# A change to a kernel

A Trainium2 kernel in raw Bass. Each change is traced through the code before it is run; then its result is given, and at the end why.

## The inputs

From the reference program:

~~~python
D_MODEL = 1024
BATCH = 1
SEQ = 256
DEPTH = 1
SB_WIDTH = D_MODEL // 2
SB_HEAD_DIM = 64
SB_HEADS = SB_WIDTH // SB_HEAD_DIM
SB_BLOCK = 128
HGRN_WIDTH = D_MODEL // 2
HGRN_HEAD_DIM = 128
HGRN_HEADS = HGRN_WIDTH // HGRN_HEAD_DIM
HGRN_CHUNK = 64
N_EXPERTS = 32
TOP_K = 4
D_FF = D_MODEL
SWIGLU_ALPHA = 1.702
SWIGLU_LIMIT = 7.0
EXPERT_BLOCK = 128
DEEPNORM_ALPHA = (2 * DEPTH) ** 0.25
DEEPNORM_BETA = (8 * DEPTH) ** -0.25
LN_EPS = 1e-5
RMS_EPS = 1e-6
IN_SPLITS = (SB_WIDTH, SB_WIDTH, SB_WIDTH, HGRN_WIDTH, HGRN_WIDTH, HGRN_WIDTH, HGRN_WIDTH, D_MODEL, D_MODEL)
IN_WIDTH = sum(IN_SPLITS)
D_CONV = D_MODEL
CONV_A_WIDTH = 3
EXPAND = 2
D_INNER = EXPAND * D_MODEL
HEAD_DIM = 64
N_HEADS = D_INNER // HEAD_DIM
N_GROUPS = 4
D_STATE = 128
SSD_CONV_WIDTH = 4
CHUNK = 128
D_XBC = D_INNER + 2 * N_GROUPS * D_STATE
D_FF_2 = 2816
FFN_CONV_WIDTH = 3
N_IN = 2 * D_MODEL + 3 * D_CONV + D_INNER + D_XBC + N_HEADS
EPS = 1e-5
DT_MIN = 1e-3
DT_MAX = 1e-1
def setup_inputs(seed=0):
    out = dict(first_inputs(seed))
    for name, value in second_inputs(seed + 1).items():
        if name != "x":
            out[name + "_2"] = value
    return out
def setup_inputs(seed=0):
    import zlib
    import numpy as np
    out = dict(_drawn_inputs(seed))
    spreads = {}
    factors = {'hgrn_lb_logits': 8.0,
     'hgrn_norm_g': 4.742,
     'router_b': 4.801,
     'expert_b_up': 8.0,
     'expert_b_down': 8.0,
     'ssd_conv_b_2': 4.252,
     'd_skip_2': 8.0,
     'ssd_norm_w_2': 5.812,
     'norm_ffn_w_2': 4.445,
     'ffn_conv_b_2': 6.36,
     'final_norm_w_2': 2.781}
    for name, (base, spread) in spreads.items():
        noise = np.random.default_rng([zlib.crc32(name.encode()), seed]).standard_normal(out[name].shape)
        drawn = base * np.exp(spread * noise) if base else spread * noise
        out[name] = __import__('jax').numpy.asarray(drawn.astype(out[name].dtype))
    for name, factor in factors.items():
        out[name] = (out[name] * factor).astype(out[name].dtype)
    return out
~~~

## The kernel

This version passes the check below. Parts that the changes do not touch are left out, as marked.

~~~python
from collections import namedtuple
from contextlib import ExitStack
import numpy as np
import concourse.bass as bass
from concourse import mybir
from concourse.alu_op_type import AluOpType as ALU
FP32 = mybir.dt.float32
F32R = mybir.dt.float32r
INT32 = mybir.dt.int32
ACT = mybir.ActivationFunctionType
LOG_EXP = "natural_log_exp_and_others"
AX = mybir.AxisListType
P = 128
T = 256
TT = T // P
D = 1024
KD = D // P
COLS = 256
RING = 3
SB_HEADS, SB_DIM = 8, 64
# ... lines 21 to 26 stand in the diff
NEG = -1.0e30
HALVES = [64, 32, 16, 8, 4, 2, 1]
SHARED = ["identity", "strict_upper", "causal", "strict_lower", "ones", "mean512", "stack_iota"]
# ... lines 30 to 51 left out
class Count:
    def __init__(self, eng, sem):
        self.eng, self.sem, self.n = eng, sem, 0
# ... lines 55 to 58 left out
    def wait(self, n=None):
        self.eng.wait_ge(self.sem, self.n if n is None else n)
class Stream:
    def __init__(self, s, sem, name, w_hi, w_lo):
        self.s, self.w_hi, self.w_lo = s, w_hi, w_lo
        self.full = s.raw_full[name]
        self.hi_done = sem(f"{name}_hi_done")
        self.lo_done = sem(f"{name}_lo_done")
        self.gemm_done = sem(f"{name}_gemm_done")
    def load(self, sp, q, s, src, kt, cols):
        n = 3 * q + s
        if not (isinstance(q, int) and q == 0):
            sp.wait_ge(self.lo_done, n - 2)
        dst = self.s.raw[:, s, 0:kt * cols].rearrange("p (k n) -> p k n", k=kt)
        sp.dma_start(dst, src).then_inc(self.full[s], 16)
    def hi(self, act, q, s, size, gemms=None):
        act.wait_ge(self.full[s], 16 * (q + 1))
        if gemms is not None:
            act.wait_ge(self.gemm_done, gemms)
        act.activation(self.w_hi[:, s, 0:size], self.s.raw[:, s, 0:size], ACT.Copy).then_inc(self.hi_done, 1)
    def lo(self, dve, q, s, size):
        dve.wait_ge(self.hi_done, 3 * q + s + 1)
        dve.tensor_tensor(self.w_lo[:, s, 0:size], self.s.raw[:, s, 0:size],
                          self.w_hi[:, s, 0:size].bitcast(FP32), ALU.subtract).then_inc(self.lo_done, 1)
# ... lines 83 to 88 stand in the diff
    pe.matmul(out, lhsT=ah, rhs=bl, start=False, stop=False, skip_group_check=shared)
    return pe.matmul(out, lhsT=al, rhs=bh, start=False, stop=stop, skip_group_check=shared)
def features_out(pe, bank, w, x, j, kt, first=True, last=True, wait_k=None):
    shared = not (first and last)
    for t in range(2):
        for k in range(kt):
# ... lines 95 to 97 left out
            m = product3(pe, bank[:, t * T:(t + 1) * T], (w[0][:, k, c], w[1][:, k, c]),
                         (x[0][:, k, :], x[1][:, k, :]), first and k == 0 and (t == 0 or not shared), last and k == kt - 1, shared)
# ... lines 100 to 107 left out
def rows_out(pe, banks, w, kt, x_of, first, last, tile_done, unit_done, shared=False):
    for t in range(TT):
        c = slice(t * P, (t + 1) * P)
        for k in range(kt):
            m = product3(pe, banks[t][:, :], (x_of(0, k)[:, c], x_of(1, k)[:, c]), (w[0][:, k, :], w[1][:, k, :]),
                         first and k == 0, last and k == kt - 1, shared)
        if last and t == 0:
            m.then_inc(tile_done, 1)
    m.then_inc(unit_done, 1)
class LayerNorm:
    def __init__(self, dve, own, h, stats, mv, var_ready, rstd_ready, g, b, h_ready):
        self.dve, self.own, self.h, self.stats, self.mv = dve, own, h, stats, mv
        self.var_ready, self.rstd_ready, self.g, self.b, self.h_ready = var_ready, rstd_ready, g, b, h_ready
# ... lines 121 to 138 left out
def inverse_root(act, own, dst, tmp, src, scale, bias, signal):
    own.add(act.activation(tmp, src, ACT.Ln, scale=scale, bias=bias))
    own.wait()
    act.activation(dst, tmp, ACT.Exp, scale=-0.5).then_inc(signal, 1)
def mixer1(nc, A, s, out_dbg=None):
    with ExitStack() as ctx:
        def sb(name, shape, dt=FP32):
            return ctx.enter_context(nc.sbuf_tensor(name, shape, dt))
        sems = []
        def sem(name):
            sems.append(nc.alloc_semaphore(name))
            return sems[-1]
        sb_hi, sb_lo = sb("sb_hi", [P, 4, T], F32R), sb("sb_lo", [P, 4, T], F32R)
# ... lines 152 to 164 stand in the diff
        half_g = sb("half_hgrn_norm", [P, HG_HEADS])
        gates = sb("gates", [P, 2 * KD, T])
# ... lines 167 to 179 left out
        spl = scratch[:, 3584:5120].rearrange("p (h b t) -> p h b t", h=4, b=3)
        spl_flat = scratch[:, 3584:5120]
        E = scratch[:, 0:1024]
        Q = scratch[:, 1024:2048]
        K = scratch[:, 2048:3072]
        tmp = scratch[:, 3072:4096]
        score = scratch[:, 4096:5632].rearrange("p (h b t) -> p h b t", h=4, b=3)
        def heads(ap):
            return ap.rearrange("p (h t) -> p h t", h=4)
        E4, Q4, K4, tmp4 = heads(E), heads(Q), heads(K), heads(tmp)
        flat = lambda t: t[:, :, :].rearrange("p h t -> p (h t)")
# ... lines 191 to 197 stand in the diff
        con_loaded, con1_loaded, small_loaded, ln_loaded = sem("con_loaded"), sem("con1_loaded"), sem("small_loaded"), sem("ln_loaded")
        rows_zero, rows_loaded, cols_ready = sem("rows_zero"), sem("rows_loaded"), sem("cols_ready")
# ... lines 200 to 206 left out
        o_mm, o_copy, o_square, ms_mm, rstd_ready, o_gated, hg_hi_done, hg_done = (sem(n) for n in (
            "o_mm", "o_copy", "o_square", "ms_mm", "rstd_ready", "o_gated", "hg_hi_done", "hg_done"))
# ... lines 209 to 219 left out
        NW = len(order)
        NB_UNITS, NO_UNITS = 4, 4
        bank_of_unit = list(range(NW)) + [NW + 2 * i for i in range(NB_UNITS)] + [NW + 8 + i for i in range(NO_UNITS)]
        gemms_after = [b + 1 for b in range(NW)] + [NW + 2 * i + 2 for i in range(NB_UNITS)] + [NW + 8 + i + 1 for i in range(NO_UNITS)]
        N_UNITS = NW + NB_UNITS + NO_UNITS
# ... lines 225 to 227 left out
                pe.wait_ge(evacuated[b % 2], b // 2)
        half_unit = lambda i: slice(i * KD * COLS // 2, (i + 1) * KD * COLS // 2)
# ... lines 230 to 239 stand in the diff
                sp.dma_start(s.h[:, t, :], A["x"][0, t * P:t * P + P, :]).then_inc(x_loaded[t], 16)
# ... lines 241 to 274 stand in the diff
            pool.dma_start(con1[:, :, :], A["constants"][:, len(SHARED) * P:].rearrange("p (n c) -> p n c", c=P)).then_inc(con1_loaded, 16)
            pool.dma_start(s.dskip[0:16, :], A["d_skip_2"][0].rearrange("(j c) -> j c", c=2)).then_inc(small_loaded, 16)
            pool.dma_start(rw[:, :, :], A["router_w"][0].rearrange("(k p) n -> p k n", p=P)).then_inc(small_loaded, 16)
            pool.dma_start(rb[:, :], A["router_b"][0].partition_broadcast(P)).then_inc(small_loaded, 16)
            pool.wait_ge(rows_zero, 1)
            for name, (tile, r, n) in s.row_map.items():
                src = A[name]
                src = src[0] if name != "hgrn_lb_logits" else src
                if len(src.shape) == 2:
                    src = src.rearrange("a (n c) -> (a n) c", c=P)
                else:
                    src = src.rearrange("(n c) -> n c", c=P)
                pool.dma_start(s.rows[r:r + n, tile, :], src).then_inc(rows_loaded, 16)
            b_up = A["expert_b_up"][0].rearrange("e (c n) -> (e c) n", n=512)
            pool.dma_start(s.bias_rows[:, :], b_up).then_inc(bias_loaded, 16)
            pool.dma_start(s.b_down[:, :], A["expert_b_down"][0]).then_inc(bias_loaded, 16)
# ... lines 291 to 299 left out
        def scalar(act):
            own = Count(act, act_own)
            for c in range(4):
                act.wait_ge(tr_done, c + 1)
# ... lines 304 to 310 stand in the diff
                act.wait_ge(st.gemm_done, gemms_after[n])
                act.activation(dst, s.bank[n % 2][:, :], func, scale=scale).then_inc(evacuated[n % 2], 1)
# ... lines 313 to 315 left out
            def z_copy(g):
                for h in range(4):
# ... lines 318 to 320 left out
                    act.activation(z[:, h, :, :].rearrange("p b t -> p (b t)"), s.bank[2 + h][:, 0:384], ACT.Copy).then_inc(z_out, 1)
# ... lines 322 to 334 left out
            def sb_out(g):
                act.wait_ge(pv_mm, g + 1)
                act.activation(pair(sb_hi, g), s.bank[6 + g][:, :], ACT.Copy).then_inc(sb_hi_done, 1)
# ... lines 338 to 347 left out
            act.activation(s.cols[:, 0:3, :].rearrange("p a t -> p (a t)"), s.bank[6][:, 0:384], ACT.Copy).then_inc(cols_ready, 1)
# ... lines 349 to 357 left out
            for c in range(2):
                act.wait_ge(st.gemm_done, 9 + c)
# ... lines 360 to 366 left out
            for n in range(12, NW):
# ... lines 368 to 371 left out
                if j == 1:
                    act.wait_ge(lv_mm, 1)
                    act.activation(score[:, :, 1, :], s.bank[2][:, :].rearrange("p (h t) -> p h t", h=4), ACT.Copy).then_inc(cross_out, 1)
                evac(n, pair(hg, n - 12) if n < 14 else pair(gates, n - 14), ACT.Tanh, 0.5)
            for c in range(2):
                act.wait_ge(o_mm, c + 1)
                act.activation(pair(Q4, c), s.bank[6 + c][:, :], ACT.Copy).then_inc(o_copy, 1)
# ... lines 379 to 387 left out
            for h in range(4):
                act.activation(hg_hi[:, h, :], Q4[:, h, :], ACT.Copy, scale=half_g[:, h:h + 1]).then_inc(hg_hi_done, 1)
            act.wait_ge(bias_mm, 1)
            for gk in range(4):
                act.activation(s.bias_t[:, :, gk, :], s.bank[4][:, P * gk:P * gk + P].rearrange("p (e c) -> p e c", c=4), ACT.Copy).then_inc(bias_ready, 1)
            split_hi(act, NW + 4)
            for c in range(4):
                act.wait_ge(hgr_out, c + 1)
                act.activation(pair(x_hi, c), pair(gates, c), ACT.Copy, scale=0.5).then_inc(merged_hi, 1)
# ... lines 397 to 401 left out
            for t in range(TT):
                act.wait_ge(var_ready, t + 1)
                inverse_root(act, own, mv[:, t, 3:4], mv[:, t, 2:3], mv[:, t, 1:2], 1.0, s.eps_ln, ln_rstd)
                for c in range(2 * t, 2 * t + 2):
                    act.wait_ge(ht_mm, c + 1)
                    act.activation(hT[:, 4 * (c % 2):4 * (c % 2) + 4, P * t:P * t + P],
                                   s.bank[HT_BANK[c]][:, :].rearrange("p (k t) -> p k t", k=4), ACT.Copy).then_inc(ht_out, 1)
# ... lines 409 to 411 left out
        def vector(dve):
# ... lines 413 to 422 left out
            for c in range(4):
                dve.wait_ge(tr_hi, c + 1)
                sl = slice(2 * c, 2 * c + 2)
                dve.tensor_tensor(x_lo[:, sl, :].rearrange("p a t -> p (a t)"), s.bank[2 + c][:, :],
# ... lines 427 to 433 stand in the diff
            diag = lambda name: C(name).unsqueeze(1).unsqueeze(1).to_broadcast([P, 4, 2, P])
            def softplus(g):
# ... lines 436 to 444 left out
            def low(dst, bank, hi, ready, signal):
                dve.wait_ge(ready[0], ready[1])
                dve.tensor_tensor(dst, bank, hi.bitcast(FP32), ALU.subtract).then_inc(signal, 1)
# ... lines 448 to 467 left out
            dve.tensor_tensor(lb[:, 1, :], l1, lb[:, 4, :], ALU.subtract).then_inc(cols_ready, 1)
# ... lines 469 to 498 left out
            def exponent_args(j):
                if j == 0:
                    last = hb[:, :, P - 1:P].to_broadcast([P, 4, P])
                    dve.tensor_tensor(E4[:, :, 0:P], last, hb[:, :, 0:P], ALU.subtract).then_inc(e_args, 1)
                    dve.tensor_copy(E4[:, :, P:T], hb[:, :, P:T]).then_inc(e_args, 1)
                else:
# ... lines 505 to 507 left out
                    dve.tensor_tensor(e0, ref, b0, ALU.subtract).then_inc(e_args, 1)
                    dve.tensor_tensor(e1, b1, ref, ALU.subtract).then_inc(e_args, 1)
# ... lines 510 to 514 left out
            for j in range(10):
# ... lines 516 to 537 left out
                if 2 <= j:
# ... lines 539 to 544 left out
                    for c in range(2):
                        src = s.bank[(2 if m % 2 else 4) + c][:, :].rearrange("p (b t) -> p b t", b=4)
# ... lines 547 to 553 left out
                        else:
                            dst = tmp[:, 512 * c:512 * c + 512].rearrange("p (b t) -> p b t", b=4)
# ... lines 556 to 594 left out
            dve.wait_ge(st.gemm_done, NW + 10)
# ... lines 596 to 625 left out
            def first_slots(t):
# ... lines 627 to 630 left out
                dve.tensor_scalar(s.onehot[:, t, :], C("stack_iota")[:, SLOTS:P], s.slot[:, t, 0:1], None, op0=ALU.is_equal).then_inc(s.first_onehot, 1)
            dve.wait_ge(out_first, 2)
            centred_rows(0)
            dve.wait_ge(st.gemm_done, NW + 12)
# ... lines 635 to 662 left out
            step(dve.tensor_scalar(s.n_steps[0:1, 2:3], cnt[0:1, 15:16], float(N_EXPERTS - ROUND), float(EXPERT_UNITS), op0=ALU.add, op1=ALU.mult))
            step(dve.tensor_scalar(s.n_steps[0:1, 1:2], cnt[0:1, 15:16], float(N_EXPERTS), 1.0 / ROUND, op0=ALU.add, op1=ALU.mult))
            dve.wait_ge(g_ready, 2)
            own.wait()
        def tensor(pe):
            pe.wait_ge(identity_loaded, 16)
            for t in range(TT):
                pe.wait_ge(x_loaded[t], 16)
                for k in range(KD):
                    c, i = k // 2, 2 * (k % 2) + t
                    m = pe.transpose(s.bank[2 + c][:, P * i:P * i + P], s.h[:, t, k * P:k * P + P], C("identity"))
# ... lines 674 to 680 stand in the diff
                    m = tokens_out(pe, s.bank[n % 2], st_w, None, KD, lambda part, k: (x_hi, x_lo)[part][:, k, :])
                else:
                    m = features_out(pe, s.bank[n % 2], st_w, (x_hi, x_lo), 0, KD)
                m.then_inc(st.gemm_done, 1)
# ... lines 685 to 720 left out
            def first_gemm():
                hi, lo = st.w(0, KD, COLS)
                for t in range(TT):
                    c, out = slice(t * P, t * P + P), s.bank[0][:, T * t:T * t + T]
                    for w, x in ((hi, x_hi), (hi, x_lo), (lo, x_hi)):
                        for k in range(KD):
                            if t == 0 and w is hi and x is x_hi:
                                pe.wait_ge(tr_hi, k // 2 + 1)
                                if k % 4 == 0:
                                    pe.wait_ge((first_hi, st.hi_done)[k // 4], 1)
                            if t == 0 and w is hi and x is x_lo:
                                pe.wait_ge(tr_free, k // 2 + 1)
                            if t == 0 and w is lo and k % 4 == 0:
                                pe.wait_ge((first_lo, st.lo_done)[k // 4], 1)
                            m = pe.matmul(out, lhsT=w[:, k, c], rhs=x[:, k, :], start=(w is hi and x is x_hi and k == 0), stop=(w is lo and k == KD - 1))
                m.then_inc(st.gemm_done, 1)
# ... lines 737 to 788 left out
            for n in range(12, NW):
                gemm(n)
                if n - 12 < 9:
# ... lines 792 to 798 stand in the diff
                    b = NW + 2 * u + j
                    wait_bank(pe, b)
                    features_out(pe, s.bank[b % 2], w, x, j, 4).then_inc(st.gemm_done, 1)
# ... lines 802 to 805 left out
            for h in range(4):
# ... lines 807 to 810 left out
                if h % 2:
                    m.then_inc(o_mm, 1)
# ... lines 813 to 826 left out
            pe.wait_ge(hg_done, 4)
            branch(2)
            branch(3)
            def merged_part(part, k):
                if part == 0:
                    pe.wait_ge(merged_done, k // 2 + 1)
                return (x_hi, x_lo)[part][:, k, :]
            for u in range(NO_UNITS):
                n, c, kh = NW + NB_UNITS + u, u // 2, u % 2
                pe.wait_ge(st.lo_done, n + 1)
# ... lines 837 to 843 stand in the diff
                for i in range(n):
                    pe.matmul(s.bank[bank][:, 0:256], lhsT=C("identity"), rhs=s.con[:, 1:3, :].rearrange("p n c -> p (n c)"), start=True, stop=True)
# ... lines 846 to 865 left out
            m0, m1 = rt[:, 0, 1, :], rt[:, 1, 1, :]
# ... lines 867 to 872 left out
            pe.matmul(s.bank[1][:, 64:64 + N_EXPERTS], lhsT=C("strict_upper"), rhs=m1, start=False, stop=True).then_inc(pos_mm, 1)
            pe.matmul(s.bank[3][:, 0:N_EXPERTS], lhsT=C("ones"), rhs=m1, start=False, stop=True).then_inc(pos_mm, 1)
# ... lines 875 to 877 left out
def experts(nc, A, s):
    UNITS = EXPERT_UNITS
    DVE_STEPS = 5 + 2 * 2
    with ExitStack() as ctx:
        def sb(name, shape, dt=FP32):
            return ctx.enter_context(nc.sbuf_tensor(name, shape, dt))
        sems = []
        def sem(name):
            sems.append(nc.alloc_semaphore(name))
            return sems[-1]
        sb("late_units_place", [P, PLACES - 4, KD * 512])
        bias_t = s.bias_t
        places, full, load = s.expert_places, s.expert_full, s.load_expert_unit
# ... lines 891 to 905 left out
        rows_out, gather_turned, scaled_ready = sem("rows_out"), sem("gather_turned"), sem("scaled_ready")
# ... lines 907 to 909 left out
        iota = C("stack_iota")[:, SLOTS:P]
        ACC = 4
        U, TB = (s.bank[0], s.bank[1]), (s.bank[2], s.bank[3])
        rows = (slice(0, SLOTS), slice(SLOTS, P))
        GATE_STEP = 1
        def n_steps(eng):
            return eng.value_load(s.n_steps[0:1, 0:1], min_val=N_EXPERTS, max_val=PASSES * N_EXPERTS)
        def n_rounds(eng):
# ... lines 918 to 925 stand in the diff
            def reload(q, j):
                sp.wait_ge(unit_mm, q * (ROUND * UNITS) + (ROUND * UNITS + j + 1))
                load(sp, PLACES + j, (q * ROUND + (ROUND + (PLACES + j) // UNITS)) % N_EXPERTS)
            with sp.Fori(0, rounds - 2) as q:
                for j in range(ROUND * UNITS):
                    reload(q, j)
            released = sp.value_load(s.n_steps[0:1, 2:3], min_val=(N_EXPERTS - ROUND) * UNITS, max_val=(PASSES * N_EXPERTS - ROUND) * UNITS)
            for j in range(PLACES, ROUND * UNITS):
                sp.wait_ge(unit_mm, released + (j - PLACES + 1))
                load(sp, j, N_EXPERTS - ROUND + j // UNITS)
            sp.dma_start(ln_gb[:, 0, :], A["ln2_g"][0].partition_broadcast(P)).then_inc(ln_loaded, 16)
            sp.dma_start(ln_gb[:, 1, :], A["ln2_b"][0].partition_broadcast(P)).then_inc(ln_loaded, 16)
# ... lines 938 to 944 left out
        def act_rows_copy(act, i):
            act.wait_ge(gather_mm, i + 1)
            act.activation(g_rows[:, :], TB[0][:, :], ACT.Copy).then_inc(rows_out, 1)
        def act_gather_copy(act, i):
            act.wait_ge(gather_turned, i + 1)
            act.activation(xg[:, :, :].rearrange("p (c q) n -> p q c n", c=2), TB[0][:, :].rearrange("p (q c n) -> p q c n", q=4, c=2),
                           ACT.Copy).then_inc(gather_out, 1)
        def act_step(act, i):
            act.wait_ge(first_mm, i + 1)
            act.activation(up_rows[:, 0, :], U[0][:, :], ACT.Copy).then_inc(up_out, 1)
            act.wait_ge(unit_mm, i * UNITS + 4)
            act.activation(up_rows[:, 1, :], U[1][:, :], ACT.Copy).then_inc(up_out, 1)
# ... lines 957 to 960 left out
            if isinstance(i, int) and i == GATE_STEP:
                act.wait_ge(gate_mm, 1)
                act.activation(s.gate_t[:, :], U[1][0:N_EXPERTS, 0:T], ACT.Copy).then_inc(gate_out, 1)
            act.wait_ge(scatter_mm, i + 1)
            act.activation(scatter[:, :], TB[1][:, 0:T], ACT.Copy).then_inc(scatter_out, 1)
            act_gather_copy(act, i + 1)
            act.wait_ge(unit_mm, i * UNITS + 6)
            act.activation(y_rows[:, :], U[0][:, :], ACT.Copy, scale=0.5).then_inc(y_out, 1)
# ... lines 969 to 983 left out
        def vector_steps(dve, steps):
# ... lines 985 to 1004 left out
            def step(i):
# ... lines 1006 to 1008 left out
                for b in range(2):
                    both = pre[:, b, :, :, :]
                    dve.wait_ge(turned, i * 2 + b + 1)
                    dve.tensor_tensor(both.rearrange("p g k n -> p (g k) n").rearrange("p a (h n) -> p a h n", h=2),
                                      TB[b][:, :].rearrange("p (a h n) -> p a h n", a=4, h=2),
                                      bias_now[:, :, 2 * b:2 * b + 2].unsqueeze(3).to_broadcast([P, 4, 2, SLOTS]), ALU.add).then_inc(bank_t_read, 1)
# ... lines 1015 to 1051 left out
        def tensor_steps(pe, first):
# ... lines 1053 to 1062 left out
            def turn_gather(i):
                pe.wait_ge(rows_out, i + 1)
                for q in range(4):
                    first = 256 * (q // 2) + q % 2
                    m = pe.transpose(TB[0][:, P * q:P * q + P], g_rows[:, first:256 * (q // 2) + 256:2], C("identity"))
# ... lines 1068 to 1072 left out
            def scatter_rows(t):
                for c in range(2):
# ... lines 1075 to 1085 stand in the diff
                        m = pe.matmul(U[b][rows[half], :], lhsT=xg[:, 2 * u + a, :], rhs=w[:, a, 512 * c:512 * c + 512],
                                      start=(first and a == 0), stop=(last and a == 1))
                return m
            def turn(b):
# ... lines 1090 to 1097 stand in the diff
                            m = pe.matmul(U[0][rows[c], :], lhsT=act_t[:, b, g, half, :], rhs=w[:, half, g, 512 * c:512 * c + 512],
                                          start=(b + half + g == 0), stop=(b + half + g == 3))
                m.then_inc(unit_mm, 1)
# ... lines 1101 to 1114 left out
            def step(q, r):
                known = isinstance(q, int)
                i = q * ROUND + r
                j = UNITS * r
                pe.wait_ge(gather_out, i + 1)
# ... lines 1120 to 1135 stand in the diff
                turn(1)
                pe.wait_ge(bank_t_read, i * 2 + 1)
# ... lines 1138 to 1149 left out
                turn_scatter()
                turn_gather(i + 1)
# ... lines 1152 to 1158 stand in the diff
                for r in range(ROUND):
                    step(0, r)
            else:
                n = n_steps(pe)
                with pe.Fori(1, n_rounds(pe)) as q:
                    for r in range(ROUND):
# ... lines 1165 to 1174 left out
def mixer2(nc, A, s):
    XBC_TAPS, A_TAPS, N_HEADS, N_GROUPS = 4, 3, 32, 4
    with ExitStack() as ctx:
        def sb(name, shape, dt=FP32):
            return ctx.enter_context(nc.sbuf_tensor(name, shape, dt))
        sems = []
        def sem(name):
            sems.append(nc.alloc_semaphore(name))
            return sems[-1]
# ... lines 1184 to 1187 left out
        with nc.sbuf_tensor("w_dt_hi", [P, KD, N_HEADS], F32R) as w_dt_hi, nc.sbuf_tensor("w_dt_lo", [P, KD, N_HEADS], F32R) as w_dt_lo:
# ... lines 1189 to 1209 left out
        st = s.back
# ... lines 1211 to 1226 left out
        cols = [2048 + COLS * c for c in range(12)] + [7168 + COLS * c for c in range(12)] + [COLS * c for c in range(4)]
# ... lines 1228 to 1230 left out
        S_OUT = [(c, kh) for kh in range(2) for c in range(4)]
        O_OUT = [(c, kh) for c in range(2) for kh in range(2)]
        N_UNITS = 56
# ... lines 1234 to 1248 left out
        def sync(sp):
            w_in = A["w_in_2"][0].rearrange("(k p) n -> p k n", p=P)
            def unit(n):
# ... lines 1252 to 1255 left out
                if n < 52:
                    cb, kh = S_OUT[n - 44]
                    return A["w_s_out_2"][0].rearrange("(a k p) n -> a p k n", p=P, k=KD)[kh, :, :, COLS * cb:COLS * cb + COLS]
                c, kh = O_OUT[n - 52]
# ... lines 1260 to 1291 left out
        def scalar(act):
# ... lines 1293 to 1362 left out
            def group_hi(g):
# ... lines 1364 to 1366 left out
                dst = ya_hi if g < 2 else u_hi
# ... lines 1368 to 1408 left out
        def vector(dve):
# ... lines 1410 to 1469 left out
            def masked_cb(g):
                dve.wait_ge(cb_mm, g + 1)
                dve.wait_ge(cb_mm, 4)
                src, dst = s.bank[3 + g], cbm[:, g, :]
# ... lines 1474 to 1497 left out
            for n in range(24, 44):
                if n == 24:
                    ya_low(3)
                if n == 25:
# ... lines 1502 to 1504 left out
                    lo = slice(N_HEADS, 2 * N_HEADS)
# ... lines 1506 to 1554 left out
        def tensor(pe):
# ... lines 1556 to 1652 left out
            for n in range(44, 48):
# ... lines 1654 to 1657 left out
                unit(n, ya, last=False)
            pe.wait_ge(y_done, 16)
            for n in range(48, 52):
                unit(n, u, first=False)
            def merged_part(part, k):
                if part == 0:
                    pe.wait_ge(merged_done, k // 2 + 1)
                return ya[part][:, k, :]
# ... lines 1666 to 1672 stand in the diff
    D_FF, TAPS = 2816, 3
    KF = D_FF // P
    UP_UNITS, DOWN_K = 2 * D_FF // COLS, (4, 4, 4, 4, 4, 2)
    N_UNITS = UP_UNITS + 2 * len(DOWN_K)
    with ExitStack() as ctx:
        def sb(name, shape, dt=FP32):
            return ctx.enter_context(nc.sbuf_tensor(name, shape, dt))
        sems = []
        def sem(name):
            sems.append(nc.alloc_semaphore(name))
            return sems[-1]
# ... lines 1684 to 1691 left out
        st, BASE = s.back, 56
# ... lines 1693 to 1741 left out
        def gpsimd(pool):
            pool.wait_ge(s.h_done, 4)
            pool.dma_start(fw[:, :], A["final_norm_w_2"].partition_broadcast(P)).then_inc(fw_loaded, 16)
        def scalar(act):
            own = Count(act, act_own)
            act.preload_act_table_set(LOG_EXP)
            for c in range(2):
                for t in range(TT):
                    square_half(act, own, 0, t, c, s.h_done)
                    if c:
                        root_of(act, own, 0, t)
                        act.activation(diag[:, t, :], C("identity"), ACT.Copy, scale=mv[:, t, 4:5]).then_inc(diag_ready, 1)
# ... lines 1754 to 1785 left out
        def vector(dve):
            own = Count(dve, dve_own)
            for k in range(KD):
                dve.wait_ge(vt_hi, 2 * (k // 2) + 2)
                dve.scalar_tensor_tensor(out=v_lo[:, k, :], in0=s.bank[3 + k // 2][:, T * (k % 2):T * (k % 2) + T], scalar=s.col("norm_ffn_w_2", k),
                                         in1=v_hi[:, k, :].bitcast(FP32), op0=ALU.mult, op1=ALU.subtract).then_inc(vt_lo, 1)
            split_lo(dve, 2)
            for n in range(UP_UNITS):
# ... lines 1794 to 1806 left out
                else:
                    c = n - UP_UNITS // 2
                    dve.wait_ge(st.gemm_done, BASE + n + 1)
# ... lines 1810 to 1816 left out
                    dve.tensor_tensor(pair(p_lo, c), pr, pair(p_hi, c).bitcast(FP32), ALU.subtract).then_inc(evac_sem[n % 3], 1)
                split_lo(dve, n + 3)
            for n in range(UP_UNITS, N_UNITS):
                split_lo(dve, n + 3)
                c, k = DOWN[n - UP_UNITS]
                if k == len(DOWN_K) - 1:
                    if c == 0:
                        dve.wait_ge(fw_loaded, 16)
                    for t in range(TT):
                        if t == 0:
                            dve.wait_ge(out_first, c + 1)
                        else:
                            dve.wait_ge(st.gemm_done, BASE + n + 1)
# ... lines 1830 to 1835 left out
        def tensor(pe):
# ... lines 1837 to 1844 left out
            def up(q, i, used, wait_k=None):
                pe.wait_ge(st.lo_done, q * 3 + i + 1 + BASE)
                if not (isinstance(used, int) and used == 0):
                    pe.wait_ge(evac_sem[i], used)
                features_out(pe, s.bank[i], st.w((BASE + i) % 3, KD, COLS), v, 0, KD, wait_k=wait_k).then_inc(st.gemm_done, 1)
# ... lines 1850 to 1860 left out
            for n in range(UP_UNITS, N_UNITS):
                c, kk = DOWN[n - UP_UNITS]
                pe.wait_ge(st.lo_done, BASE + n + 1)
                if c == 0:
                    wait_features(kk)
                rows_out(pe, s.bank[4 + 2 * c:6 + 2 * c], st.w((BASE + n) % 3, DOWN_K[kk], 512), DOWN_K[kk], lambda part, k: (p_hi, p_lo)[part][:, 4 * kk + k, :],
                         kk == 0, kk == len(DOWN_K) - 1, out_first, st.gemm_done)
        return Programs(sync, gpsimd, scalar, vector, tensor)
def whole_block(nc, A, out):
    with ExitStack() as ctx:
        def sb(name, shape, dt=FP32):
            return ctx.enter_context(nc.sbuf_tensor(name, shape, dt))
        s = Shared()
        s.bank = [ctx.enter_context(nc.psum_tensor(f"bank{i}", [P, 512], FP32)) for i in range(8)]
        s.raw = sb("raw_weights", [P, RING, KD * COLS])
        s.h = sb("hidden", [P, TT, D])
        s.con = sb("shared_constants", [P, len(SHARED), P])
        s.rows, s.cols = sb("parameter_rows", [P, 3, P]), sb("parameter_cols", [P, 3, P])
        s.dskip = sb("d_skip_pairs", [16, 2])
# ... lines 1880 to 1888 left out
        def colrange(name, i, n):
            tile, r, _ = s.row_map[name]
            return s.cols[:, tile, r + i:r + i + n]
# ... lines 1892 to 1901 stand in the diff
            else:
                w = A["expert_w_down"][0].rearrange("e (c p g) n -> e p c (g n)", p=P, g=2)[bass.ds(e, 1), :, 2 * (u - 4):2 * (u - 4) + 2, :]
                sp.dma_start(place.rearrange("p (c n) -> p c n", c=2), w.rearrange("o p c n -> (o p) c n")).then_inc(full, 16)
        s.load_expert_unit = load_expert_unit
        def load_first(sp, i):
            c0 = 2 * D + COLS * i
            w = A["w_in_2"][0].rearrange("(k p) n -> p k n", p=P)[:, :, c0:c0 + COLS]
            sp.dma_start(s.raw[:, i, :].rearrange("p (k n) -> p k n", k=KD), w).then_inc(s.raw_full["back"][i], 16)
        s.load_first = load_first
        with nc.sbuf_tensor("expert_weights", [P, 3, KD * 512], FP32) as s.expert_weights, \
                nc.sbuf_tensor("bias_rows", [P, 512], FP32) as s.bias_rows, \
                nc.sbuf_tensor("bias_t", [P, N_EXPERTS, 4, 4], FP32) as s.bias_t, \
# ... lines 1914 to 1921 stand in the diff
            first_experts, expert_programs = experts(nc, A, s)
        with nc.Block() as block:
# ... lines 1924 to 1945 left out
        w_hi, w_lo = sb("back_w_hi", [P, RING, KD * COLS], F32R), sb("back_w_lo", [P, RING, KD * COLS], F32R)
        s.back = Stream(s, nc.alloc_semaphore, "back", w_hi, w_lo)
# ... lines 1948 to 1992 left out
~~~

## The check

Each version is built for the chip and then run in the instruction-level simulator with its race detector on. The run must end, and the outputs must be finite and agree with the reference within bounds. A version can fail by a data race, a semaphore race, a deadlock, NaN or inf, wrong values, a read of memory that it has not written, or a refusal by the build. The simulator fills memory that was never written with NaN and refuses most reads of bytes that still belong to an earlier tile.

## Change 1, to the kernel above

~~~diff
--- before.py
+++ after.py
@@ -21,6 +21,8 @@
 HG_HEADS, HG_DIM = 4, 128
 N_EXPERTS, TOP_K, SLOTS = 32, 4, 64
 EXPERT_UNITS, PLACES, ROUND = 6, 8, 4
+EXTRA = {23: PLACES}
+FRONT_TAIL = 7792
 PASSES = T // SLOTS
 DEEPNORM_ALPHA = 2.0 ** 0.25
 LN_EPS, HG_EPS, RMS_EPS = 1e-5, 1e-6, 1e-5
@@ -83,6 +85,30 @@
     def w(self, s, kt, cols):
         return (self.w_hi[:, s, 0:kt * cols].rearrange("p (k n) -> p k n", k=kt),
                 self.w_lo[:, s, 0:kt * cols].rearrange("p (k n) -> p k n", k=kt))
+class FrontStream:
+    SLOTS = RING + 1
+    def __init__(self, s, sem, w_hi, spare):
+        self.full, self.w_hi = s.raw_full["m1"], w_hi
+        self.slots = [s.raw[:, i, :] for i in range(RING)] + [spare[:, :]]
+        self.hi_done, self.lo_done, self.gemm_done = sem("m1_hi_done"), sem("m1_lo_done"), sem("m1_gemm_done")
+    def raw(self, n):
+        return self.slots[(n + 2) % self.SLOTS]
+    def load(self, sp, n, src, kt, cols, gemms=None):
+        if gemms is not None:
+            sp.wait_ge(self.gemm_done, gemms)
+        dst = self.raw(n)[:, 0:kt * cols].rearrange("p (k n) -> p k n", k=kt)
+        sp.dma_start(dst, src).then_inc(self.full[n % self.SLOTS], 16)
+    def hi(self, act, n, gemms=None):
+        act.wait_ge(self.full[n % self.SLOTS], 16 * (n // self.SLOTS + 1))
+        if gemms is not None:
+            act.wait_ge(self.gemm_done, gemms)
+        act.activation(self.w_hi[:, n % RING, :], self.raw(n), ACT.Copy).then_inc(self.hi_done, 1)
+    def lo(self, dve, n):
+        dve.wait_ge(self.hi_done, n + 1)
+        dve.tensor_tensor(self.raw(n).bitcast(F32R), self.raw(n), self.w_hi[:, n % RING, :].bitcast(FP32), ALU.subtract).then_inc(self.lo_done, 1)
+    def w(self, n, kt, cols):
+        return (self.w_hi[:, n % RING, 0:kt * cols].rearrange("p (k n) -> p k n", k=kt),
+                self.raw(n)[:, 0:kt * cols].bitcast(F32R).rearrange("p (k n) -> p k n", k=kt))
 def product3(pe, out, lhs, rhs, start, stop, shared=False):
     (ah, al), (bh, bl) = lhs, rhs
     pe.matmul(out, lhsT=ah, rhs=bh, start=start, stop=False, skip_group_check=shared)
@@ -152,13 +178,13 @@
         hg_hi, hg_lo = sb("hg_hi", [P, 4, T], F32R), sb("hg_lo", [P, 4, T], F32R)
         x_hi, x_lo = sb("x_hi", [P, KD, T], F32R), sb("x_lo", [P, KD, T], F32R)
         w_hi = sb("m1_w_hi", [P, RING, KD * COLS], F32R)
-        w_lo = sb("m1_w_lo", [P, RING, KD * COLS], F32R)
+        spare = sb("m1_spare_slot", [P, KD * COLS])
         con1 = sb("mixer1_constants", [P, len(MIXER1), P])
         early = s.expert_weights[:, :, :].rearrange("p u n -> p (u n)")
         def in_place(region, at, a, n):
             return region[:, at:at + a * n].rearrange("p (a n) -> p a n", a=a)
-        scratch = early[:, 0:5632]
-        v_tok = in_place(early, 5632, TT, 512)
+        scratch = early[:, 1024:6656]
+        v_tok = in_place(early, 0, TT, 512)
         i_tok = in_place(early, 6656, TT, 512)
         hq, hk, hb, hlf = (in_place(early, 7680 + 1024 * i, HG_HEADS, T) for i in range(4))
         hg = sb("hgate", [P, HG_HEADS, T])
@@ -191,7 +217,7 @@
         q_f, k_f, b_f = flat(hq), flat(hk), flat(hb)
         hT = gates[:, 0:KD, :]
         ln_g, ln_b = (gates[:, 8 + 4 * i:12 + 4 * i, :].rearrange("p a t -> p (a t)") for i in range(2))
-        st = Stream(s, sem, "m1", w_hi, w_lo)
+        st = FrontStream(s, sem, w_hi, spare)
         evacuated = [sem(f"m1_evacuated{i}") for i in range(2)]
         x_loaded, identity_loaded = [sem(f"x_tile{t}_loaded") for t in range(TT)], sem("identity_loaded")
         first_hi, first_lo, levels_zero = sem("first_hi"), sem("first_lo"), sem("levels_zero")
@@ -230,10 +256,12 @@
         s.alpha_identity, s.gate_t, s.g_ready, s.first_h_ready = alpha_identity, gate_t, g_ready, h_ready
         def split_hi(act, n):
             if n < N_UNITS:
-                st.hi(act, n // 3, n % 3, KD * COLS, gemms_after[n - 3] if n >= 3 else None)
+                st.hi(act, n, gemms_after[n - RING] if n >= RING else None)
         def split_lo(dve, n):
             if n < N_UNITS:
-                st.lo(dve, n // 3, n % 3, KD * COLS)
+                st.lo(dve, n)
+        def load_slot(sp, n, src, kt, cols):
+            st.load(sp, n, src, kt, cols, gemms_after[n - st.SLOTS] if n >= st.SLOTS else None)
         def sync(sp):
             sp.dma_start(s.con[:, 0, :], A["constants"][:, 0:P]).then_inc(identity_loaded, 16)
             for t in range(TT):
@@ -241,34 +269,41 @@
             w_in = A["w_in"][0].rearrange("(k p) n -> p k n", p=P)
             for n, (seg, c) in enumerate(order):
                 c0 = SEG[seg] + COLS * c
-                st.load(sp, n // 3, n % 3, w_in[:, :, c0:c0 + COLS], KD, COLS)
+                load_slot(sp, n, w_in[:, :, c0:c0 + COLS], KD, COLS)
                 if n == RING - 1:
                     rest = A["constants"][:, P:len(SHARED) * P].rearrange("p (n c) -> p n c", c=P)
                     sp.dma_start(s.con[:, 1:len(SHARED), :], rest).then_inc(con_loaded, 16)
-            n = NW
-            for name in ("w_branch_sb", "w_branch_hgrn"):
-                for c in range(2):
-                    w = A[name][0].rearrange("(k p) n -> p k n", p=P)
-                    st.load(sp, n // 3, n % 3, w[:, :, 512 * c:512 * c + 512], 4, 512)
-                    n += 1
-            for c in range(2):
-                for kh in range(2):
-                    w = A["w_out"][0].rearrange("(k p) n -> p k n", p=P)
-                    st.load(sp, n // 3, n % 3, w[:, 4 * kh:4 * kh + 4, 512 * c:512 * c + 512], 4, 512)
-                    n += 1
+                if n == 15:
+                    for j, p in EXTRA.items():
+                        s.load_expert_unit(sp, j, j // EXPERT_UNITS, p)
+            branch_w = [(name, c) for name in ("w_branch_sb", "w_branch_hgrn") for c in range(2)]
+            for u, (name, c) in enumerate(branch_w):
+                w = A[name][0].rearrange("(k p) n -> p k n", p=P)
+                load_slot(sp, NW + u, w[:, :, 512 * c:512 * c + 512], 4, 512)
+            def load_out(u):
+                c, kh = u // 2, u % 2
+                w = A["w_out"][0].rearrange("(k p) n -> p k n", p=P)
+                load_slot(sp, NW + NB_UNITS + u, w[:, 4 * kh:4 * kh + 4, 512 * c:512 * c + 512], 4, 512)
+            sp.wait_ge(o_mm, 2)
+            s.load_expert_unit(sp, 2, 0)
+            load_out(0)
+            s.load_expert_unit(sp, 3, 0)
+            load_out(1)
+            sp.wait_ge(hg_done, 4)
+            s.load_expert_unit(sp, 1, 0)
+            load_out(2)
             sp.wait_ge(hgr_out, 4)
             sp.dma_start(ln_g, A["ln1_g"][0].partition_broadcast(P)).then_inc(ln_loaded, 16)
             sp.dma_start(ln_b, A["ln1_b"][0].partition_broadcast(P)).then_inc(ln_loaded, 16)
-            sp.wait_ge(hg_done, 4)
-            for j in (1, 2, 3):
-                s.load_expert_unit(sp, j, 0)
-            sp.wait_ge(st.gemm_done, NW + 8)
+            load_out(3)
             s.load_expert_unit(sp, 4, 0)
-            sp.wait_ge(st.lo_done, N_UNITS - 1)
+            sp.wait_ge(st.gemm_done, gemms_after[NW + NB_UNITS + 1])
             s.load_expert_unit(sp, 0, 0)
-            sp.wait_ge(st.gemm_done, NW + 12)
-            for j in range(5, PLACES):
-                s.load_expert_unit(sp, j, j // EXPERT_UNITS)
+            sp.wait_ge(st.gemm_done, gemms_after[NW + NB_UNITS + 2])
+            s.load_expert_unit(sp, 6, 1)
+            sp.wait_ge(st.gemm_done, gemms_after[NW + NB_UNITS + 3])
+            s.load_expert_unit(sp, 5, 0)
+            s.load_expert_unit(sp, 7, 1)
         def gpsimd(pool):
             pool.memset(s.rows[:, :, :], 0.0).then_inc(rows_zero, 1)
             pool.wait_ge(st.full[1], 16)
@@ -304,7 +339,7 @@
                 act.activation(x_hi[:, 2 * c:2 * c + 2, :].rearrange("p a t -> p (a t)"), s.bank[2 + c][:, :], ACT.Copy).then_inc(tr_hi, 1)
             act.wait_ge(st.full[0], 16)
             for i in range(2):
-                act.activation(w_hi[:, 0, half_unit(i)], s.raw[:, 0, half_unit(i)], ACT.Copy).then_inc((first_hi, st.hi_done)[i], 1)
+                act.activation(w_hi[:, 0, half_unit(i)], st.raw(0)[:, half_unit(i)], ACT.Copy).then_inc((first_hi, st.hi_done)[i], 1)
             for n in range(1, RING):
                 split_hi(act, n)
             def evac(n, dst, func, scale=1.0):
@@ -427,7 +462,7 @@
                                   x_hi[:, sl, :].rearrange("p a t -> p (a t)").bitcast(FP32), ALU.subtract).then_inc(tr_free, 1)
             for i in range(2):
                 dve.wait_ge((first_hi, st.hi_done)[i], 1)
-                dve.tensor_tensor(w_lo[:, 0, half_unit(i)], s.raw[:, 0, half_unit(i)], w_hi[:, 0, half_unit(i)].bitcast(FP32),
+                dve.tensor_tensor(st.raw(0)[:, half_unit(i)].bitcast(F32R), st.raw(0)[:, half_unit(i)], w_hi[:, 0, half_unit(i)].bitcast(FP32),
                                   ALU.subtract).then_inc((first_lo, st.lo_done)[i], 1)
             for n in range(1, RING):
                 split_lo(dve, n)
@@ -674,7 +709,7 @@
                     if t == 1 and k % 2:
                         m.then_inc(tr_done, 1)
             def gemm(n):
-                st_w = st.w(n % 3, KD, COLS)
+                st_w = st.w(n, KD, COLS)
                 pe.wait_ge(st.lo_done, n + 1)
                 wait_bank(pe, n)
                 if order[n][0] in ("sv", "hi"):
@@ -792,7 +827,7 @@
                     level(n - 12)
             def branch(u, between=None):
                 n = NW + u
-                w = st.w(n % 3, 4, 512)
+                w = st.w(n, 4, 512)
                 x = (sb_hi, sb_lo) if u < 2 else (hg_hi, hg_lo)
                 pe.wait_ge(st.lo_done, n + 1)
                 for j in range(2):
@@ -837,7 +872,7 @@
                 if u == 0:
                     wait_bank(pe, NW + 8)
                     wait_bank(pe, NW + 9)
-                rows_out(pe, s.bank[2 * c:2 * c + 2], st.w(n % 3, 4, 512), 4, lambda part, k: merged_part(part, 4 * kh + k),
+                rows_out(pe, s.bank[2 * c:2 * c + 2], st.w(n, 4, 512), 4, lambda part, k: merged_part(part, 4 * kh + k),
                          kh == 0 and c == 0, kh == 1, out_first, st.gemm_done, c == 1)
             pe.wait_ge(bias_ready, 4)
             def keep_clock(n, bank):
@@ -918,8 +953,10 @@
             return eng.value_load(s.n_steps[0:1, 1:2], min_val=N_EXPERTS // ROUND, max_val=PASSES * N_EXPERTS // ROUND)
         def first_sync(sp):
             for j in range(PLACES, PLACES + ROUND * UNITS):
-                sp.wait_ge(unit_mm, j - PLACES + 1)
-                load(sp, j, j // UNITS)
+                if j not in EXTRA:
+                    last = j - 2 * PLACES if j - PLACES in EXTRA else j - PLACES
+                    sp.wait_ge(unit_mm, last + 1)
+                    load(sp, j, j // UNITS)
         def sync(sp):
             n = n_steps(sp)
             rounds = n_rounds(sp)
@@ -1075,11 +1112,18 @@
                     m = pe.matmul(s.bank[ACC + 2 * t + c][:, :], lhsT=scatter[rows[c], P * t:P * t + P], rhs=y_rows[rows[c], :],
                                   start=False, stop=True, skip_group_check=True)
                 return m
+            def place_of(q, j):
+                return EXTRA[j] if isinstance(q, int) and j in EXTRA else j % PLACES
             def unit_loaded(q, j):
-                pe.wait_ge(full[j % PLACES], (q * (ROUND * UNITS // PLACES) + j // PLACES + 1) * 16)
-            def up_part(j, b, first, last):
+                p = place_of(q, j)
+                if p >= PLACES:
+                    pe.wait_ge(full[p], 16)
+                else:
+                    skipped = 0 if isinstance(q, int) else sum(x % PLACES == p for x in EXTRA)
+                    pe.wait_ge(full[p], (q * (ROUND * UNITS // PLACES) + (j // PLACES + 1 - skipped)) * 16)
+            def up_part(q, j, b, first, last):
                 u = j % UNITS
-                w = places[j % PLACES].rearrange("p (a n) -> p a n", a=2)
+                w = places[place_of(q, j)].rearrange("p (a n) -> p a n", a=2)
                 for a in range(2):
                     for half in range(2):
                         c = 2 * b + half
@@ -1090,8 +1134,8 @@
                 for gk in range(4):
                     m = pe.transpose(TB[b][:, P * gk:P * gk + P], up_rows[:, b, gk:512:4], C("identity"))
                 m.then_inc(turned, 1)
-            def down_part(j, b):
-                w = places[j % PLACES].rearrange("p (c g n) -> p c g n", c=2, g=2)
+            def down_part(q, j, b):
+                w = places[place_of(q, j)].rearrange("p (c g n) -> p c g n", c=2, g=2)
                 for half in range(2):
                     for g in range(2):
                         for c in range(2):
@@ -1120,16 +1164,16 @@
                 if known and r == GATE_STEP + 1:
                     pe.wait_ge(gate_out, 1)
                 unit_loaded(q, j)
-                up_part(j, 1, True, False)
+                up_part(q, j, 1, True, False)
                 pe.wait_ge(y_out, i + 1)
-                up_part(j, 0, True, False).then_inc(unit_mm, 1)
+                up_part(q, j, 0, True, False).then_inc(unit_mm, 1)
                 for u in range(1, 3):
                     unit_loaded(q, j + u)
-                    up_part(j + u, 0, False, False)
-                    up_part(j + u, 1, False, False).then_inc(unit_mm, 1)
+                    up_part(q, j + u, 0, False, False)
+                    up_part(q, j + u, 1, False, False).then_inc(unit_mm, 1)
                 unit_loaded(q, j + 3)
-                up_part(j + 3, 0, False, True).then_inc(first_mm, 1)
-                up_part(j + 3, 1, False, True).then_inc(unit_mm, 1)
+                up_part(q, j + 3, 0, False, True).then_inc(first_mm, 1)
+                up_part(q, j + 3, 1, False, True).then_inc(unit_mm, 1)
                 pe.wait_ge(up_out, i * 2 + 1)
                 turn(0)
                 pe.wait_ge(up_out, i * 2 + 2)
@@ -1152,7 +1196,7 @@
                 for b in range(2):
                     unit_loaded(q, j + 4 + b)
                     pe.wait_ge(act_ready, i * 2 + b + 1)
-                    down_part(j + 4 + b, b)
+                    down_part(q, j + 4 + b, b)
             if first:
                 gather(0)
                 turn_gather(0)
@@ -1666,7 +1710,7 @@
             for n in range(52, 56):
                 c, kh = O_OUT[n - 52]
                 pe.wait_ge(st.lo_done, n + 1)
-                rows_out(pe, s.bank[4 + 2 * c:6 + 2 * c], st.w(n % 3, 4, 512), 4, lambda part, k: merged_part(part, 4 * kh + k),
+                rows_out(pe, s.bank[4 + 2 * c:6 + 2 * c], st.w(n, 4, 512), 4, lambda part, k: merged_part(part, 4 * kh + k),
                          kh == 0, kh == 1, out_first, st.gemm_done)
         return Programs(sync, gpsimd, scalar, vector, tensor)
 def ffn(nc, A, s):
@@ -1892,10 +1936,11 @@
         s.colrange = colrange
         s.col = lambda name, i: colrange(name, i, 1)
         s.out = out
-        s.raw_full = {name: [nc.alloc_semaphore(f"{name}_raw_full{i}") for i in range(RING)] for name in ("m1", "back")}
-        s.expert_full = [nc.alloc_semaphore(f"expert_place{p}_full") for p in range(PLACES)]
-        def load_expert_unit(sp, j, e):
-            u, place, full = j % EXPERT_UNITS, s.expert_places[j % PLACES], s.expert_full[j % PLACES]
+        s.raw_full = {name: [nc.alloc_semaphore(f"{name}_raw_full{i}") for i in range(n)] for name, n in (("m1", FrontStream.SLOTS), ("back", RING))}
+        s.expert_full = [nc.alloc_semaphore(f"expert_place{p}_full") for p in range(PLACES + len(EXTRA))]
+        def load_expert_unit(sp, j, e, p=None):
+            p = j % PLACES if p is None else p
+            u, place, full = j % EXPERT_UNITS, s.expert_places[p], s.expert_full[p]
             if u < 4:
                 w = A["expert_w_up"][0].rearrange("e (u p a) n -> e u p (a n)", p=P, a=2)[bass.ds(e, 1), u, :, :]
                 sp.dma_start(place, w.rearrange("o p n -> (o p) n")).then_inc(full, 16)
@@ -1914,8 +1959,10 @@
                 nc.sbuf_tensor("b_down", [N_EXPERTS, D], FP32) as s.b_down, \
                 nc.sbuf_tensor("onehot", [P, TT, SLOTS], FP32) as s.onehot:
             s.expert_places = [s.raw[:, 0:2, :].rearrange("p a n -> p (a n)")] + [s.expert_weights[:, u, :] for u in range(3)]
-            with nc.sbuf_tensor("expert_weights_late", [P, PLACES - 4, KD * 512], FP32) as late:
-                s.expert_places += [late[:, i, :] for i in range(PLACES - 4)]
+            with nc.sbuf_tensor("expert_weights_late", [P, PLACES - 4, KD * 512], FP32) as late, \
+                    nc.sbuf_tensor("front_tail_place", [P, FRONT_TAIL], FP32), \
+                    nc.sbuf_tensor("expert_weights_extra", [P, len(EXTRA), KD * 512], FP32) as extra:
+                s.expert_places += [late[:, i, :] for i in range(PLACES - 4)] + [extra[:, i, :] for i in range(len(EXTRA))]
             s.first_onehot = nc.alloc_semaphore("first_onehot")
             first_programs, first_sems = mixer1(nc, A, s)
             s.h_ready = nc.alloc_semaphore("m2_h_ready")
~~~

### Trace

1. The hunks, in order.
- Constants: `EXTRA = {23: PLACES}` and `FRONT_TAIL = 7792`.
- New class `FrontStream`: four raw slots (three in `s.raw`, one `spare`). `lo` overwrites the raw slot in place, and `w(n, …)` takes the unit number and reduces it inside.
- mixer1 buffers: `w_lo` gives way to `spare` [P, 2048]; `scratch` moves to early[1024:6656] and `v_tok` to early[0:1024].
- `st = FrontStream(...)`, `split_hi`, `split_lo`, new `load_slot`.
- mixer1 `sync`: new load order and new waits, plus unit 23 into place 8 after n == 15.
- `scalar`, `vector`, `tensor` of mixer1: unit 0 through `st.raw(0)`; `gemm`, `branch` and the out units call `st.w(n, …)`.
- experts: `first_sync` skips 23; `place_of`, `unit_loaded`, `up_part` and `down_part` take q.
- mixer2 tensor: `st.w(n % 3, 4, 512)` becomes `st.w(n, 4, 512)`.
- whole_block: four `m1` full semaphores, nine `expert_full`, tail and extra tensors.

2. Slots of `FrontStream`: `(n + 2) % 4` gives n=0→2, 1→3 (spare), 2→0, 3→1, 4→2. The semaphore is `full[n % 4]`, and unit n waits for 16·(n//4+1): unit 0 waits 16, unit 4 waits 32. Can two loads on one semaphore be in flight? `load_slot` for n ≥ 4 waits `gemms_after[n - 4]`, so unit 4 is issued after GEMM 0, which followed lo 0, hi 0 and full 16. Closed, including the Trainium skill's DMA page warning about two DMAs in flight that share one semaphore.

3. In-place low part: `self.raw(n).bitcast(F32R)` is written on the vector engine from the same addresses, element for element. `lo` waits `hi_done` n+1, so the activation's read of raw is finished. The PE waits `lo_done` n+1 and the next load waits for the GEMM. Output and input overlap exactly, without a shift. `w_hi[:, n % RING]` is rewritten at n only after `gemms_after[n - 3]`. The order holds for n=0, n=12 and the last unit.

4. Does a 4×512 unit fill a slot? 4·512 = 2048 = KD·COLS, so `hi` and `lo` over the whole slot read only loaded bytes. The write into `spare` comes from unit 1's load before its `hi`. Closed.

5. Counts at the front tail: the gates occupy `n - 14` onward with eight pairs in [P, 16, T], so NW is 22 and N_UNITS is 30. Units 22..29 use raw slots 0,1,2,3,0,1,2,3. Place 0 is `s.raw[:, 0:2]`; its load waits `gemms_after[27]` = 22+8+1+1 = 32, which is after units 26 and 27, the last users of slots 0 and 1. Closed.

6. Places 1 to 3 over `early`: place 2 is early[4096:8192], holding tmp (4096:5120), score (5120:6656), i_tok (6656:7680) and half of hq. It is loaded after `o_mm` ≥ 2, when the output matmuls are finished. Place 1, early[0:4096], holds v_tok, E, Q and K; Q4 is read by the gated output, and the load waits `hg_done` 4. Whether the square of the output writes into place 2 or 3 is decided by left-out lines, so no finding rests there.

7. Expert counting: place 7 receives units 7, 15 and then 31; unit 23 goes to place 8. Unit 31 in `first_sync` has `j - PLACES` = 23 in EXTRA, so last = 31 − 16 = 15 and `unit_mm` 16 is awaited: the last reader of place 7 is finished. On the PE, unit 23 with q=0 waits `full[8]` 16. For q=1, j=7 the wait is 3 + (0 + 1 − 1) = 3 fills, which matches 7, 15, 31. Expert 23//6 = 3, u = 5. Closed.

8. Space: `w_lo` leaves 24 KiB, `spare` adds 8 KiB, and `extra` adds 16 KiB in its own range behind a 31168-byte reservation. The total cannot be formed from the printed lines. The tail tensor is only an address reservation, and nothing reads it.

9. The mixer2 hunk: is `st` there a `FrontStream`? mixer2 has `st = s.back`, and whole_block has `s.back = Stream(s, nc.alloc_semaphore, "back", w_hi, w_lo)`. So `st` is the old class, which the diff leaves as it was: `self.w_hi[:, s, 0:kt * cols]` and `self.w_lo[:, s, 0:kt * cols]`, with no modulo on `s`.

10. The numbers there: `for n in range(52, 56)` now calls `st.w(52, 4, 512)` first, then 53, 54 and 55. `back_w_hi` has shape [P, RING, KD * COLS] = [P, 3, 2048], so the legal middle indices are 0, 1 and 2. Index 52 would start at element 52·2048 = 106496 of a partition row that ends at 6144 elements. The earlier call gave 52 % 3 = 1.

11. Can anything rescue that index? Taken without a bound, 52 · 8192 bytes is 425984 bytes past the tensor's start, while the Trainium skill's SBUF page gives 224 KiB per partition. The operand is outside both the tensor and the memory. The ffn call keeps `(BASE + n) % 3`, so only mixer2's last four units are hit. The slice is formed in Python while mixer2's tensor program is emitted, for every schedule.

12. Weighing: the front stream, the in-place low part and the extra place close on their waits. The mixer2 index is certain and independent of timing; whether it is caught when the access pattern is formed or when it is read, it is an access out of bounds. The forecast is failure by an out-of-bounds access to `back_w_hi` and `back_w_lo` at index 52, with a refusal by the build as the neighbouring label.

Verdict before the run: it reads memory that it has not written, or goes out of bounds (chance of passing: 3 in 100).

### Result

The version was refused by the build.

~~~text
IndexError: index 52 for dimension 1 is out of range [0, 3) for [128, 3, 2048]. Note bass does not support negative indexing.
  line 2018, in whole_block: @block.tensor
  line 2021, in _: mixer_programs.tensor(pe)
  line 1713, in tensor: rows_out(pe, s.bank[4 + 2 * c:6 + 2 * c], st.w(n, 4, 512), 4, lambda part, k: merged_part(part, 4 * kh + k),
  line 86, in w: return (self.w_hi[:, s, 0:kt * cols].rearrange("p (k n) -> p k n", k=kt),
~~~

## Trying a fix

Steps 9 and 10 found it: `st` in mixer2 is `s.back`, the unchanged `Stream`, so index 52 meets dimension 1 of [128, 3, 2048] at line 1713. The repair has to supply `n % 3` at that call alone, since `FrontStream.w` reduces its own argument.

~~~diff
--- before.py
+++ after.py
@@ -1711,5 +1711,5 @@
                 c, kh = O_OUT[n - 52]
                 pe.wait_ge(st.lo_done, n + 1)
-                rows_out(pe, s.bank[4 + 2 * c:6 + 2 * c], st.w(n, 4, 512), 4, lambda part, k: merged_part(part, 4 * kh + k),
+                rows_out(pe, s.bank[4 + 2 * c:6 + 2 * c], st.w(n % 3, 4, 512), 4, lambda part, k: merged_part(part, 4 * kh + k),
                          kh == 0, kh == 1, out_first, st.gemm_done)
         return Programs(sync, gpsimd, scalar, vector, tensor)
~~~

Units 52 to 55 again take ring indices 1, 2, 0, 1, the slots their loads fill, so the message cannot return. The patch adds no wait, count or space. The risk left is a fault that the refusal hid: the front stream's waits, places 1 to 3 loaded over regions whose last readers stand in left-out lines, and the address of the extra place. The printed waits close, which makes a pass more likely than not. Chance of passing: 77 in 100.

The patched version was refused by the build.

~~~text
DOES NOT COMPILE: [INTERNAL_ERROR] [NCC_INLA001] Unhandled exception with message: === BIR verification failed ===
Reason: Instruction output is consumed by FP32r matmult I-1143 but is not rounded to FP32r
Instruction: I-55
Opcode: DMACopy
Instruction Source: (DMACopy: I-55)Source Kernel "kernel:"File "kernel.py",line 100
Output index: 0
Argument AP:
Access Pattern: [[6144,128],[256,8],[1,256]]
Offset: 4096
Memory Location: {raw_weights}@SB<0,16512>(128x24576)#Internal DebugInfo: <raw_weights||[128, 3, 2048]>
[cut]
~~~

### A second try, on top of the first

The first fault is gone; the build now reaches a check that it hid. The message names I-55, a DMA into `raw_weights` at offset 4096, which is raw slot 2, unit 0's under `(n + 2) % self.SLOTS`, and FP32r matmul I-1143 as its reader. `FrontStream.lo` and `w` set it off: the low part shares the tensor that a plain FP32 DMA fills, and the verifier rejects that writer although `lo` rounds later. The rest is cut. A repair can supply low parts in F32R memory that no DMA fills. The old spare can hold low slot 0; two more, allocated last in mixer1, likely fall on the extra place, free until unit 23 is loaded, so that load moves behind the last GEMM. Raw returns to three slots, each freed by `lo_done`.

~~~diff
--- before.py
+++ after.py
@@ -87,14 +87,17 @@
                 self.w_lo[:, s, 0:kt * cols].rearrange("p (k n) -> p k n", k=kt))
 class FrontStream:
-    SLOTS = RING + 1
+    SLOTS = RING
     def __init__(self, s, sem, w_hi, spare):
         self.full, self.w_hi = s.raw_full["m1"], w_hi
-        self.slots = [s.raw[:, i, :] for i in range(RING)] + [spare[:, :]]
+        self.slots = [s.raw[:, i, :] for i in range(RING)]
+        self.lows = [spare[:, :]]
         self.hi_done, self.lo_done, self.gemm_done = sem("m1_hi_done"), sem("m1_lo_done"), sem("m1_gemm_done")
     def raw(self, n):
-        return self.slots[(n + 2) % self.SLOTS]
-    def load(self, sp, n, src, kt, cols, gemms=None):
-        if gemms is not None:
-            sp.wait_ge(self.gemm_done, gemms)
+        return self.slots[n % self.SLOTS]
+    def low(self, n):
+        return self.lows[n % RING]
+    def load(self, sp, n, src, kt, cols):
+        if n >= self.SLOTS:
+            sp.wait_ge(self.lo_done, n - self.SLOTS + 1)
         dst = self.raw(n)[:, 0:kt * cols].rearrange("p (k n) -> p k n", k=kt)
         sp.dma_start(dst, src).then_inc(self.full[n % self.SLOTS], 16)
@@ -106,8 +109,8 @@
     def lo(self, dve, n):
         dve.wait_ge(self.hi_done, n + 1)
-        dve.tensor_tensor(self.raw(n).bitcast(F32R), self.raw(n), self.w_hi[:, n % RING, :].bitcast(FP32), ALU.subtract).then_inc(self.lo_done, 1)
+        dve.tensor_tensor(self.low(n), self.raw(n), self.w_hi[:, n % RING, :].bitcast(FP32), ALU.subtract).then_inc(self.lo_done, 1)
     def w(self, n, kt, cols):
         return (self.w_hi[:, n % RING, 0:kt * cols].rearrange("p (k n) -> p k n", k=kt),
-                self.raw(n)[:, 0:kt * cols].bitcast(F32R).rearrange("p (k n) -> p k n", k=kt))
+                self.low(n)[:, 0:kt * cols].rearrange("p (k n) -> p k n", k=kt))
 def product3(pe, out, lhs, rhs, start, stop, shared=False):
     (ah, al), (bh, bl) = lhs, rhs
@@ -179,5 +182,5 @@
         x_hi, x_lo = sb("x_hi", [P, KD, T], F32R), sb("x_lo", [P, KD, T], F32R)
         w_hi = sb("m1_w_hi", [P, RING, KD * COLS], F32R)
-        spare = sb("m1_spare_slot", [P, KD * COLS])
+        spare = sb("m1_w_lo_first", [P, KD * COLS], F32R)
         con1 = sb("mixer1_constants", [P, len(MIXER1), P])
         early = s.expert_weights[:, :, :].rearrange("p u n -> p (u n)")
@@ -255,4 +258,6 @@
         half_unit = lambda i: slice(i * KD * COLS // 2, (i + 1) * KD * COLS // 2)
         s.alpha_identity, s.gate_t, s.g_ready, s.first_h_ready = alpha_identity, gate_t, g_ready, h_ready
+        low_tail = sb("m1_w_lo_tail", [P, RING - 1, KD * COLS], F32R)
+        st.lows += [low_tail[:, i, :] for i in range(RING - 1)]
         def split_hi(act, n):
             if n < N_UNITS:
@@ -262,5 +267,5 @@
                 st.lo(dve, n)
         def load_slot(sp, n, src, kt, cols):
-            st.load(sp, n, src, kt, cols, gemms_after[n - st.SLOTS] if n >= st.SLOTS else None)
+            st.load(sp, n, src, kt, cols)
         def sync(sp):
             sp.dma_start(s.con[:, 0, :], A["constants"][:, 0:P]).then_inc(identity_loaded, 16)
@@ -274,7 +279,4 @@
                     rest = A["constants"][:, P:len(SHARED) * P].rearrange("p (n c) -> p n c", c=P)
                     sp.dma_start(s.con[:, 1:len(SHARED), :], rest).then_inc(con_loaded, 16)
-                if n == 15:
-                    for j, p in EXTRA.items():
-                        s.load_expert_unit(sp, j, j // EXPERT_UNITS, p)
             branch_w = [(name, c) for name in ("w_branch_sb", "w_branch_hgrn") for c in range(2)]
             for u, (name, c) in enumerate(branch_w):
@@ -298,5 +300,5 @@
             load_out(3)
             s.load_expert_unit(sp, 4, 0)
-            sp.wait_ge(st.gemm_done, gemms_after[NW + NB_UNITS + 1])
+            sp.wait_ge(st.lo_done, N_UNITS - 1)
             s.load_expert_unit(sp, 0, 0)
             sp.wait_ge(st.gemm_done, gemms_after[NW + NB_UNITS + 2])
@@ -305,4 +307,6 @@
             s.load_expert_unit(sp, 5, 0)
             s.load_expert_unit(sp, 7, 1)
+            for j, p in EXTRA.items():
+                s.load_expert_unit(sp, j, j // EXPERT_UNITS, p)
         def gpsimd(pool):
             pool.memset(s.rows[:, :, :], 0.0).then_inc(rows_zero, 1)
@@ -463,5 +467,5 @@
             for i in range(2):
                 dve.wait_ge((first_hi, st.hi_done)[i], 1)
-                dve.tensor_tensor(st.raw(0)[:, half_unit(i)].bitcast(F32R), st.raw(0)[:, half_unit(i)], w_hi[:, 0, half_unit(i)].bitcast(FP32),
+                dve.tensor_tensor(st.low(0)[:, half_unit(i)], st.raw(0)[:, half_unit(i)], w_hi[:, 0, half_unit(i)].bitcast(FP32),
                                   ALU.subtract).then_inc((first_lo, st.lo_done)[i], 1)
             for n in range(1, RING):
~~~

No DMA writes the low tensors, and every matmul reading them sees the vector engine's F32R output. Low slot n % 3 is rewritten only after `hi`, hence after GEMM n - 3; place 0 waits for `lo_done` 29, covering units 27 and 28. The two tail slots take 16 KiB, the size of `extra`. New risks: the space total if `FRONT_TAIL` does not match the front's end, and left-out readers behind the early loads of places 1 to 3. A pass stays likelier than not. Chance of passing: 72 in 100.

The patched version passed the check.

The run confirms both repairs together for the build and the simulator (not run on a chip); the first repair was built alone and removed the index message, while no hunk of the second was tested alone. The patch cures the second fault for the check with separate F32R low parts. It gives up the fourth raw slot, the in-place low part and the early load of unit 23, while the extra place and the other early loads stay. That the tail slots fall on the extra place is a guess at left-out lines. If they do, unit 23's DMA later fills the same bytes through the tensor `extra`, so the second try's "F32R memory that no DMA fills" is true of the low tensors only, not of their bytes.

## Why change 1 failed

Two build rules decide. The first is the builder's bound on an index, stated by the first message; before the change, `n % 3` at mixer2's call kept that index inside the ring of the old `Stream`, which takes a slot and does not reduce it.

The second rule comes from the later message: the verifier wants an instruction like this DMACopy, whose output an FP32r matmul consumes, to round it to FP32r, and it counts the DMA that fills the raw tensor among the writers of such an operand. The vector engine's subtraction into `self.raw(n).bitcast(F32R)` stands between that DMA and the matmul and covers the same bytes, but it did not satisfy the verifier. Before the change `w_lo` was a tensor of its own, declared F32R, and only the subtraction's output served as the low part, so the FP32 DMA into `s.raw` met no FP32r matmul. Both refusals come at build time, on every schedule.

On a chip. The build refuses this version, so no program exists and nothing reaches a chip.

The trace in hindsight. The first fault was reached by steps 9 and 10. Step 12 mislabelled it: it chose "an access out of bounds" and put the build's refusal second. Step 11 had already said that the slice is formed in Python while the program is emitted. A constant index on a tensor of declared shape is met there, so the address 425984 bytes past the start belongs to an access that is never formed.

Step 3 missed the second fault. It closed the in-place low part on ordering and on the exact overlap of addresses, which hold, but did not ask whether the build takes an F32R view of an FP32 tensor filled by DMA as a matmul operand. Step 12 repeated that the in-place low part closes on its waits. The run after the index was mended shows the refusal.

Step 6 names half of `hq` among place 2's contents but does not test its last reader. The patched version keeps that load and its wait, and passed. Steps 9 and 10 hold.

To carry over. When a helper's argument changes meaning from a ring slot to a unit number, check at each edited call which class the object there belongs to; a constant index outside the declared shape is a build refusal, not a run-time access. When a result moves in place, check besides order and overlap which instructions write the tensor that an FP32r matmul reads: the build refused a plain FP32 DMA into it, although a write in F32R comes between the DMA and the matmul.
